# Ordering of the chained PSUM-to-SBUF sums in the Strassen-Winograd q/k/conv projections on the Vector engine

A Trainium2 kernel in raw Bass, reviewed for correctness before it was run.

## The reference

~~~python
import math
import jax
import jax.numpy as jnp
from jax import lax
import numpy as np
D_MODEL = 1024
BATCH = 1
SEQ = 2048
DEPTH = 1
D_MIX = D_MODEL
D_MLSTM = D_MIX // 2
N_MLSTM_HEADS = 4
MLSTM_HEAD_DIM = D_MLSTM // N_MLSTM_HEADS
D_CONV = D_MIX - D_MLSTM
CONV_WIDTH = 3
CHUNK = 64
FORGET_BIAS_LO = 3.0
FORGET_BIAS_HI = 6.0
N_GROUPS = 4
EXPERTS_PER_GROUP = 8
N_EXPERTS = N_GROUPS * EXPERTS_PER_GROUP
TOP_K = 2
D_FF_EXPERT = D_MODEL // 2
MOE_BLOCK = 128
RMS_EPS = 1e-6
F_OFF = 4 * D_MLSTM + N_MLSTM_HEADS
D_PROJ = 4 * D_MLSTM + 2 * N_MLSTM_HEADS + 3 * D_CONV
SPLIT_POINTS = (
    D_MLSTM,
    2 * D_MLSTM,
    3 * D_MLSTM,
    4 * D_MLSTM,
    4 * D_MLSTM + N_MLSTM_HEADS,
    4 * D_MLSTM + 2 * N_MLSTM_HEADS,
    4 * D_MLSTM + 2 * N_MLSTM_HEADS + D_CONV,
    4 * D_MLSTM + 2 * N_MLSTM_HEADS + 2 * D_CONV,
)
kernel_name = "hymba_mlstm_shortconv_hmoe_block"
def rms_norm(x, g):
    xf = x.astype(jnp.float32)
    y = xf * lax.rsqrt(jnp.mean(xf * xf, axis=-1, keepdims=True) + RMS_EPS)
    return (y * g.astype(jnp.float32)).astype(x.dtype)
def mlstm_chunkwise(q, k, v, log_i, log_f):
    b_sz, s_len, n_h, d_h = q.shape
    n_c = s_len // CHUNK
    def to_chunks(t):
        return t.reshape(b_sz, n_c, CHUNK, n_h, d_h).transpose(0, 3, 1, 2, 4)
    def gate_chunks(t):
        return t.reshape(b_sz, n_c, CHUNK, n_h).transpose(0, 3, 1, 2)
    qc, kc, vc = to_chunks(q), to_chunks(k), to_chunks(v)
    li, lf = gate_chunks(log_i), gate_chunks(log_f)
    b_cum = jnp.cumsum(lf, axis=-1)
    g_tot = b_cum[..., -1]
    a_end = g_tot[..., None] - b_cum + li
    m_loc = jnp.max(a_end, axis=-1)
    def step(carry, xs):
        c_st, n_st, m_st = carry
        k_c, v_c, a_c, g_c, ml_c = xs
        m_new = jnp.maximum(g_c + m_st, ml_c)
        decay = jnp.exp(g_c + m_st - m_new)
        w = jnp.exp(a_c - m_new[..., None])
        c_new = decay[..., None, None] * c_st + jnp.einsum('bhl,bhle,bhld->bhed', w, v_c, k_c)
        n_new = decay[..., None] * n_st + jnp.einsum('bhl,bhld->bhd', w, k_c)
        return (c_new, n_new, m_new), (c_st, n_st, m_st)
    init = (
        jnp.zeros((b_sz, n_h, d_h, d_h), jnp.float32),
        jnp.zeros((b_sz, n_h, d_h), jnp.float32),
        jnp.zeros((b_sz, n_h), jnp.float32),
    )
    xs = (
        jnp.moveaxis(kc, 2, 0),
        jnp.moveaxis(vc, 2, 0),
        jnp.moveaxis(a_end, 2, 0),
        jnp.moveaxis(g_tot, 2, 0),
        jnp.moveaxis(m_loc, 2, 0),
    )
    _, (c_prev, n_prev, m_prev) = lax.scan(step, init, xs)
    c_prev = jnp.moveaxis(c_prev, 0, 2)
    n_prev = jnp.moveaxis(n_prev, 0, 2)
    m_prev = jnp.moveaxis(m_prev, 0, -1)
    causal = jnp.tril(jnp.ones((CHUNK, CHUNK), dtype=bool))
    d_log = b_cum[..., :, None] - b_cum[..., None, :] + li[..., None, :]
    d_log = jnp.where(causal, d_log, -jnp.inf)
    inter_log = b_cum + m_prev[..., None]
    m_t = jnp.maximum(inter_log, jnp.max(d_log, axis=-1))
    scores = jnp.einsum('bhcld,bhcjd->bhclj', qc, kc) * jnp.exp(d_log - m_t[..., None])
    w_inter = jnp.exp(inter_log - m_t)
    num = jnp.einsum('bhclj,bhcje->bhcle', scores, vc) + w_inter[..., None] * jnp.einsum(
        'bhced,bhcld->bhcle', c_prev, qc)
    den = jnp.sum(scores, axis=-1) + w_inter * jnp.einsum('bhcd,bhcld->bhcl', n_prev, qc)
    h = num / jnp.maximum(jnp.abs(den), jnp.exp(-m_t))[..., None]
    return h.transpose(0, 2, 3, 1, 4).reshape(b_sz, s_len, n_h, d_h)
def short_gated_conv(gate_b, gate_c, xin, conv_w):
    u = gate_c * xin
    up = jnp.pad(u, ((0, 0), (CONV_WIDTH - 1, 0), (0, 0)))
    s_len = u.shape[1]
    z = conv_w[0] * up[:, 0:s_len] + conv_w[1] * up[:, 1:s_len + 1] + conv_w[2] * up[:, 2:s_len + 2]
    return gate_b * z
def hier_moe(h, w_group, b_group, w_expert, b_expert, w_gate, w_up, w_down):
    n_tok, d = h.shape
    hf = h.astype(jnp.float32)
    group_logits = hf @ w_group.astype(jnp.float32) + b_group.astype(jnp.float32)
    group_prob = jax.nn.softmax(group_logits, axis=-1)
    g_sel = jnp.argmax(group_logits, axis=-1)
    p_g = jnp.take_along_axis(group_prob, g_sel[:, None], axis=1)[:, 0]
    exp_logits = (hf @ w_expert.astype(jnp.float32) + b_expert.astype(jnp.float32)).reshape(
        n_tok, N_GROUPS, EXPERTS_PER_GROUP)
    in_group = jnp.take_along_axis(exp_logits, g_sel[:, None, None], axis=1)[:, 0]
    top_val, top_idx = lax.top_k(in_group, TOP_K)
    top_w = jax.nn.softmax(top_val, axis=-1) * p_g[:, None]
    expert_id = g_sel[:, None] * EXPERTS_PER_GROUP + top_idx
    nk = n_tok * TOP_K
    flat_e = expert_id.reshape(nk).astype(jnp.int32)
    flat_tok = jnp.repeat(jnp.arange(n_tok, dtype=jnp.int32), TOP_K)
    flat_w = top_w.reshape(nk).astype(h.dtype)
    counts = jnp.bincount(flat_e, length=N_EXPERTS)
    starts = jnp.cumsum(counts) - counts
    padded = ((counts + MOE_BLOCK - 1) // MOE_BLOCK) * MOE_BLOCK
    pends = jnp.cumsum(padded)
    pstarts = pends - padded
    order = jnp.argsort(flat_e)
    sorted_e = flat_e[order]
    rank = jnp.arange(nk, dtype=jnp.int32) - starts[sorted_e]
    dest = pstarts[sorted_e] + rank
    n_blocks = -(-nk // MOE_BLOCK) + N_EXPERTS
    cap = n_blocks * MOE_BLOCK
    buf_tok = jnp.zeros((cap,), jnp.int32).at[dest].set(flat_tok[order])
    buf_w = jnp.zeros((cap,), h.dtype).at[dest].set(flat_w[order])
    block_start = jnp.arange(n_blocks, dtype=jnp.int32) * MOE_BLOCK
    block_e = jnp.clip(jnp.searchsorted(pends, block_start, side='right'), 0, N_EXPERTS - 1)
    xb = h[buf_tok].reshape(n_blocks, MOE_BLOCK, d)
    def expert_block(args):
        x_blk, e = args
        a = x_blk @ w_gate[e]
        u = x_blk @ w_up[e]
        return (jax.nn.silu(a) * u) @ w_down[e]
    yb = lax.map(expert_block, (xb, block_e)).reshape(cap, d)
    return jnp.zeros((n_tok, d), h.dtype).at[buf_tok].add(buf_w[:, None] * yb)
def hybrid_layer(x, norm_mix, w_in, b_in, conv_w, w_out, norm_ffn,
                 w_group, b_group, w_expert, b_expert, w_gate, w_up, w_down):
    b_sz, s_len, d = x.shape
    hn = rms_norm(x, norm_mix)
    proj = hn @ w_in + b_in
    q, k, v, o, ig, fg, cb, cc, cx = jnp.split(proj, SPLIT_POINTS, axis=-1)
    heads = (b_sz, s_len, N_MLSTM_HEADS, MLSTM_HEAD_DIM)
    qf = q.astype(jnp.float32).reshape(heads) * (MLSTM_HEAD_DIM ** -0.5)
    kf = k.astype(jnp.float32).reshape(heads)
    vf = v.astype(jnp.float32).reshape(heads)
    log_i = ig.astype(jnp.float32)
    log_f = jax.nn.log_sigmoid(fg.astype(jnp.float32))
    h_m = mlstm_chunkwise(qf, kf, vf, log_i, log_f).reshape(b_sz, s_len, D_MLSTM)
    y_m = (jax.nn.sigmoid(o.astype(jnp.float32)) * h_m).astype(x.dtype)
    y_c = short_gated_conv(cb, cc, cx, conv_w)
    x = x + jnp.concatenate([y_m, y_c], axis=-1) @ w_out
    hn2 = rms_norm(x, norm_ffn)
    moe = hier_moe(hn2.reshape(b_sz * s_len, d), w_group, b_group, w_expert, b_expert,
                   w_gate, w_up, w_down)
    return x + moe.reshape(b_sz, s_len, d)
def setup_inputs(seed: int = 0) -> dict:
    key = jax.random.key(seed)
    ks = jax.random.split(key, 16)
    nrm = jax.random.normal
    x = nrm(ks[0], (BATCH, SEQ, D_MODEL), jnp.float32)
    norm_mix = 1.0 + 0.02 * nrm(ks[1], (DEPTH, D_MODEL), jnp.float32)
    w_in = nrm(ks[2], (DEPTH, D_MODEL, D_PROJ), jnp.float32) * (D_MODEL ** -0.5)
    b_in = 0.01 * nrm(ks[3], (DEPTH, D_PROJ), jnp.float32)
    b_in = b_in.at[:, F_OFF:F_OFF + N_MLSTM_HEADS].add(
        jnp.linspace(FORGET_BIAS_LO, FORGET_BIAS_HI, N_MLSTM_HEADS, dtype=jnp.float32))
    conv_w = nrm(ks[4], (DEPTH, CONV_WIDTH, D_CONV), jnp.float32) * (CONV_WIDTH ** -0.5)
    w_out = nrm(ks[5], (DEPTH, D_MIX, D_MODEL), jnp.float32) * (D_MIX ** -0.5)
    norm_ffn = 1.0 + 0.02 * nrm(ks[6], (DEPTH, D_MODEL), jnp.float32)
    w_group = nrm(ks[7], (DEPTH, D_MODEL, N_GROUPS), jnp.float32) * (D_MODEL ** -0.5)
    b_group = 0.01 * nrm(ks[8], (DEPTH, N_GROUPS), jnp.float32)
    w_expert = nrm(ks[9], (DEPTH, D_MODEL, N_EXPERTS), jnp.float32) * (D_MODEL ** -0.5)
    b_expert = 0.01 * nrm(ks[10], (DEPTH, N_EXPERTS), jnp.float32)
    w_gate = nrm(ks[11], (DEPTH, N_EXPERTS, D_MODEL, D_FF_EXPERT), jnp.float32) * (D_MODEL ** -0.5)
    w_up = nrm(ks[12], (DEPTH, N_EXPERTS, D_MODEL, D_FF_EXPERT), jnp.float32) * (D_MODEL ** -0.5)
    w_down = nrm(ks[13], (DEPTH, N_EXPERTS, D_FF_EXPERT, D_MODEL), jnp.float32) * (D_FF_EXPERT ** -0.5)
    norm_final = 1.0 + 0.02 * nrm(ks[14], (D_MODEL,), jnp.float32)
    return {
        'x': x, 'norm_mix': norm_mix, 'w_in': w_in, 'b_in': b_in, 'conv_w': conv_w,
        'w_out': w_out, 'norm_ffn': norm_ffn, 'w_group': w_group, 'b_group': b_group,
        'w_expert': w_expert, 'b_expert': b_expert, 'w_gate': w_gate, 'w_up': w_up,
        'w_down': w_down, 'norm_final': norm_final,
    }
def reference(x, norm_mix, w_in, b_in, conv_w, w_out, norm_ffn, w_group, b_group,
              w_expert, b_expert, w_gate, w_up, w_down, norm_final):
    for l in range(DEPTH):
        x = hybrid_layer(x, norm_mix[l], w_in[l], b_in[l], conv_w[l], w_out[l], norm_ffn[l],
                         w_group[l], b_group[l], w_expert[l], b_expert[l],
                         w_gate[l], w_up[l], w_down[l])
    return rms_norm(x, norm_final)
_drawn_inputs = setup_inputs
def setup_inputs(seed=0):
    import zlib
    import numpy as np
    out = dict(_drawn_inputs(seed))
    spreads = {}
    factors = {'b_group': 6.146, 'b_expert': 4.629, 'norm_final': 8.26, 'norm_ffn': 2.729}
    for name, (base, spread) in spreads.items():
        noise = np.random.default_rng([zlib.crc32(name.encode()), seed]).standard_normal(out[name].shape)
        drawn = base * np.exp(spread * noise) if base else spread * noise
        out[name] = jnp.asarray(drawn.astype(out[name].dtype))
    for name, factor in factors.items():
        out[name] = (out[name] * factor).astype(out[name].dtype)
    return out
~~~

## The kernel before

This version failed with a data race:

~~~text
RaceCondition: Single-core race (core 0)
READ(qT) without proper synchronization with prior op WRITE(qT) which is DVE instruction #31, but this READ is only synchronized with DVE instructions through #28.
Prior Instruction I-7080 : DVE TensorTensor out=[dt.float32@qT_set+1536:[[2048, 128], [1, 256]]] in=[dt.float32@ps_proj_set+512:[[1024, 128], [1, 256]], dt.float32@qT_set+1536:[[2048, 128], [1, 256]]] op=AluOpType.add  update:S[sums_out]++1
Current Instruction I-7120 : DVE TensorScalarPtr out=[dt.float32@qT_set+1536:[[2048, 128], [1, 256]]] in=[dt.float32@ps_proj_set+256:[[1024, 128], [1, 256]], dt.float32@by_channel_set+11:[[48, 128], [1, 1]], dt.float32@qT_set+1536:[[2048, 128], [1, 256]]] op0=AluOpType.add reverse0=False op1=AluOpType.add reverse1=False apply_transpose=False is_tensor_scalar_addr=False is_scalar_tensor_tensor=True is_tensor_tensor_scan=False negate_second_output=False  update:S[sums_out]++1
~~~

Parts that the change does not touch are left out, as marked.

~~~python
import math
from contextlib import ExitStack
import concourse.bass as bass
from concourse import mybir
P = 128
F32 = mybir.dt.float32
I32 = mybir.dt.int32
ALU = mybir.AluOpType
ACT = mybir.ActivationFunctionType
AX = mybir.AxisListType
H = 4
CW = 3
NG, EG = 4, 8
CAP = 160
EPS = 1e-6
NEG = -1e30
def build(nc, x, xT_d, w_slots, channel_d, bias_d, w_out, w_router, late_d, gfin_d, w_gu, w_dn, out):
    _, S, D = x.shape
    NE, FF = w_gu.shape[0], w_dn.shape[1] * 256
    DM = D // 2
    DH = DM // H
    KT = D // P
    NTILE = S // P
    CT = 4
    TB = CT * P
    NB = S // TB
    MT = DM // P
    FT = FF // P
    GATES = 4 * DM
    CONV = GATES + 2 * H
    WC = 256
    WG = WC + 2 * H
    SLOTS_B = 14
    E1 = DH + 1
    OVMAX = (2 * S) // CAP
    OVS = 5
    OVG = OVMAX // OVS
    R1 = CAP - P
    TQ = P // R1
    TC = D // TQ
    NR = NG + NE
    QS = float(DH) ** -0.5
# ... lines 43 to 45 left out
    hn2_d = nc.dram_tensor("hn2_rows", (S + CAP, D), F32, kind="Internal").ap()
    x2_d = nc.dram_tensor("x2_rows", (S + CAP, D), F32, kind="Internal").ap()
    over_d = nc.dram_tensor("over_slots", (OVMAX * CAP + P, 2), F32, kind="Internal").ap()
    with ExitStack() as ctx:
        sems = {}
        def S_(name):
            if name not in sems:
                sems[name] = ctx.enter_context(nc.semaphore(name))
            return sems[name]
        def sb(name, shape, dt=F32):
            return ctx.enter_context(nc.sbuf_tensor(name, shape, dt))
        PROJ = ctx.enter_context(nc.psum_tensor("ps_proj", [P, 2, 512], F32))
        SC = ctx.enter_context(nc.psum_tensor("ps_scores", [P, 512], F32))
        RB = ctx.enter_context(nc.psum_tensor("ps_rows", [P, 512], F32))
        NUM = ctx.enter_context(nc.psum_tensor("ps_num", [P, 2, 512], F32))
        STA = ctx.enter_context(nc.psum_tensor("ps_state", [P, 2, 512], F32))
        NBANK = [SC, RB]
        NCOL = KT + 5 * MT + CW * MT + KT
# ... lines 64 to 116 left out
        NWS = KT // 2
# ... lines 118 to 127 left out
        JT = 2 * CT
# ... lines 129 to 176 left out
        NU = len(uses)
# ... lines 178 to 180 left out
        KH, TH = KT // 2, TB // 2
        SPLIT = ["q", "q", "k", "k", "cc", "cx", "cb", "cc", "cx", "cb"]
        NS, RUN = len(SPLIT), 4
        weights_of = [0, 1, 2, 3, 8, 9, 10, 11, 12, 13]
        def later(s, x_, h):
            y_ = 1 - x_
            return [(y_, [(s, 6, 0, True), (s, 5, 1, False)], [(s, "u2", 0), (s, "u4", 1)]),
                    (x_, [(s, 2, h, False), (s, 7, 1 - h, True)], [(s, "c11", h), (s, "c22", 1 - h), (s, "u3", 1 - h)]),
                    (y_, [(s, 3, 0, True), (s, 4, 1, False)], [(s, "c12", 0), (s, "c21", 1)])]
        def single(s, x_):
# ... lines 191 to 199 left out
        RQ = len(rounds)
        rounds += single(4, 0) + pair(5, 0) + pair(7, 1) + single(9, 0)
        NR_ = len(rounds)
# ... lines 203 to 205 left out
        NPART, NSUM = len(parts_of), len(sums_of)
        part_no = {p: n + 1 for n, p in enumerate(parts_of)}
        sum_no = {p: n + 1 for n, p in enumerate(sums_of)}
        def part_end(b, s, i):
            return b * NPART + part_no[s, i]
        def summed(b, s, name):
            return b * NSUM + sum_no[s, name]
        def emptied_round(b, r):
            s, name, h = rounds[r][2][-1]
            return summed(b, s, name)
        def target(s, m, t):
            kind = SPLIT[s]
# ... lines 218 to 236 left out
        NCONST = 2
        NRC = 13 + TQ
        OG = 5
# ... lines 240 to 337 left out
        def _(pe):
# ... lines 339 to 422 left out
            for b in range(NB):
# ... lines 424 to 463 left out
                for c in range(CT):
                    q = b * CT + c
                    cs = slice(c * P, (c + 1) * P)
                    if c == 0:
                        pe.wait_ge(S_("sums_out"), summed(b, RUN - 1, "c21"))
                    pe.wait_ge(S_("state_ready"), q + 1)
                    for h in range(H):
# ... lines 471 to 538 left out
            GU = [PROJ[:, 0, :], PROJ[:, 1, :], SC[:], RB[:]]
            YM = [STA[:, 1, :], NUM[:, 0, :]]
            YT = NUM[:, 1, 0:TC]
# ... lines 542 to 606 left out
        def _(act):
# ... lines 608 to 625 left out
            with act.Fori(0, NB) as b:
# ... lines 627 to 653 left out
                WCOL, ACOL, MCOL = CT * H, 0, 4 * CT * H
# ... lines 655 to 963 left out
        def _(dve):
# ... lines 965 to 973 left out
                    dve.scalar_tensor_tensor(out=hnT[:, k, :], in0=hnT[:, k, :], scalar=gmix[:, k:k + 1], in1=RB[:],
                                             op0=ALU.mult, op1=ALU.mult).then_inc(S_("hnT_ready"), 1)
            dve.wait_ge(S_("masks_ready"), 1)
            norm_diagonals(0)
            dve.wait_ge(S_("by_channel_loaded"), 16)
            for half in range(2):
                norm_scaled(0, half)
            def x_sums(b, which):
                b11, b12 = hnT[:, 0:KH, 0:TH], hnT[:, 0:KH, TH:TB]
                b21, b22 = hnT[:, KH:KT, 0:TH], hnT[:, KH:KT, TH:TB]
                ready = S_("xsum_ready")
                if 1 in which:
                    dve.wait_ge(S_("hnT_ready"), (b + 1) * KT)
                    dve.tensor_tensor(xsum[0], b12, b11, ALU.subtract).then_inc(ready, 1)
                    dve.wait_ge(ready, b * 4 + 1)
                    dve.tensor_tensor(xsum[1], b22, xsum[0], ALU.subtract).then_inc(ready, 1)
                if 3 in which:
                    dve.tensor_tensor(xsum[2], b22, b12, ALU.subtract).then_inc(ready, 1)
                    dve.wait_ge(ready, b * 4 + 2)
                    dve.tensor_tensor(xsum[3], b21, xsum[1], ALU.subtract).then_inc(ready, 1)
            x_sums(0, (1, 3))
            dve.sem_inc(S_("state_ready"), 1)
            def logits(g, t):
                dve.wait_ge(S_("logits_done"), g + 1)
                dve.wait_ge(S_("rs2_ready"), g + 1)
                dve.scalar_tensor_tensor(out=lg[:, t, :], in0=STA[:, 0, 0:NR], scalar=st2[:, t % 2, 1:2], in1=brt,
                                         op0=ALU.mult, op1=ALU.add).then_inc(S_("logits_emptied"), 1)
            def area(at, *shape):
                n = 1
                for d_ in shape:
                    n *= d_
                v = picks[:, at:at + n]
                if len(shape) == 2:
                    v = v.rearrange("p (a b) -> p a b", b=shape[1])
                if len(shape) == 3:
                    v = v.rearrange("p (a b c) -> p a b c", b=shape[1], c=shape[2])
                return v
            T = CT
            ex = area(0, T, NG + 1)
            gmax = area(20, T, 1)
            pmax = area(24, T, 1)
            v1 = area(28, T, 1)
            v2 = area(32, T, 1)
            ohg = area(36, T, NG)
            pick = area(52, T, NG)
            se = area(68, T, EG)
            oh1 = area(100, T, EG)
            oh2 = area(132, T, EG)
            pk8 = area(164, T, EG)
            both = area(384, T, NE)
            gl, el = lg[:, :, 0:NG], lg[:, :, NG:NR]
            m_ = [masks[:, j * CT * NE:(j + 1) * CT * NE].rearrange("p (t e) -> p t e", t=CT) for j in range(2)]
            rt = S_("route_step")
            NSTEP = 48
            mk = masks.rearrange("p (i e) -> p i e", e=NE)
            pr = prods.rearrange("p (i e) -> p i e", e=NE)
            tw3 = tok_w.rearrange("p (i v e) -> p i v e", v=2, e=NE)
            o4 = order[:, EG - NG:EG].unsqueeze(1).broadcast_to([P, T, NG])
            o8 = order[:].unsqueeze(1).broadcast_to([P, T, EG])
            def group(tile, r):
                return tile[:, bass.ds(r, 1), :].rearrange("p o n -> p (o n)")
            class Steps:
                def __init__(self, r, n):
                    self.r, self.n = r, n
                def then(self, ins):
                    self.n += 1
                    ins.then_inc(rt, 1)
                    dve.wait_ge(rt, self.r * NSTEP + self.n)
            def first_of_max(st, oh, pk, val, mx, od_):
                w = list(oh.shape)
                st.then(dve.tensor_tensor(pk, val, mx.broadcast_to(w), ALU.is_ge))
                st.then(dve.tensor_tensor(pk, pk, od_, ALU.mult))
                st.then(dve.tensor_reduce(pmax, pk, AX.X, ALU.max))
                st.then(dve.tensor_tensor(oh, pk, pmax.broadcast_to(w), ALU.is_equal))
            def route_groups(r):
                st = Steps(r, 0)
                dve.wait_ge(S_("logits_emptied"), r * CT)
                st.then(dve.tensor_reduce(gmax, gl, AX.X, ALU.max))
                st.then(dve.tensor_tensor(ex[:, :, 0:NG], gl, gmax.broadcast_to([P, T, NG]), ALU.subtract))
                first_of_max(st, ohg, pick, gl, gmax, o4)
                return st.n
            def route_first(r, n):
                st = Steps(r, n)
                b4 = prods[:, 0:T * NE].rearrange("p (t e g) -> p t e g", t=T, g=NG)
                el4 = el.rearrange("p t (g e) -> p t e g", g=NG)
                for t in range(T):
                    i_ = dve.tensor_tensor(b4[:, t], el4[:, t], ohg[:, t].unsqueeze(1).broadcast_to([P, EG, NG]), ALU.mult)
                st.then(i_)
                st.then(dve.tensor_reduce(se, b4, AX.X, ALU.add))
                st.then(dve.tensor_reduce(v1, se, AX.X, ALU.max))
                first_of_max(st, oh1, pk8, se, v1, o8)
                return st.n
            def route_second(r, n):
                st = Steps(r, n)
                st.then(dve.scalar_tensor_tensor(out=se, in0=oh1, scalar=NEG, in1=se, op0=ALU.mult, op1=ALU.add))
                st.then(dve.tensor_reduce(v2, se, AX.X, ALU.max))
                first_of_max(st, oh2, pk8, se, v2, o8)
                st.then(dve.tensor_tensor(ex[:, :, NG:NG + 1], v2, v1, ALU.subtract))
                dve.sem_inc(S_("route_exp_in"), 1)
                return st.n
            def route_masks(r, n):
                st = Steps(r, n)
                for mm_, oh in zip(m_, (oh1, oh2)):
                    for g in range(NG):
                        i_ = dve.tensor_tensor(mm_[:, :, g * EG:(g + 1) * EG], oh,
                                               ohg[:, :, g:g + 1].broadcast_to([P, T, EG]), ALU.mult)
                st.then(i_)
                st.then(dve.tensor_tensor(both, m_[0], m_[1], ALU.add))
                return st.n
            def route_counts(r, n):
                st = Steps(r, n)
                st.then(dve.tensor_copy(before[:, 0], before[:, CT]))
                for t in range(CT):
                    st.then(dve.tensor_tensor(before[:, t + 1], before[:, t], both[:, t], ALU.add))
                dve.sem_inc(S_("mask_ready"), 1)
                return st.n
            def route_weights(r, n):
                st = Steps(r, n)
                wj = group(weight, r).rearrange("p (j t) -> p j t", j=2)
                dve.wait_ge(S_("route_exp"), r)
                st.then(dve.tensor_reduce(pmax, ex[:, :, 0:NG], AX.X, ALU.add))
                st.then(dve.tensor_scalar(v1, ex[:, :, NG:NG + 1], 1.0, None, ALU.add))
                st.then(dve.tensor_tensor(v2, v1, pmax, ALU.mult))
                st.then(dve.reciprocal(wj[:, 0].unsqueeze(2), v2))
                st.then(dve.tensor_tensor(wj[:, 1].unsqueeze(2), ex[:, :, NG:NG + 1], wj[:, 0].unsqueeze(2), ALU.mult))
                return st.n
            def route_rows(r, n):
                st = Steps(r, n)
                st.then(dve.tensor_tensor(tw3[:, :, 0], mk, group(tokp, r).unsqueeze(2).broadcast_to([P, JT, NE]), ALU.mult))
                st.then(dve.tensor_tensor(tw3[:, :, 1], mk, group(weight, r).unsqueeze(2).broadcast_to([P, JT, NE]),
                                          ALU.mult))
                return st.n
            def route_expert(r, n):
                st = Steps(r, n)
                st.then(dve.tensor_tensor(pr, mk, eidx[:].unsqueeze(1).broadcast_to([P, JT, NE]), ALU.mult))
                st.then(dve.tensor_reduce(group(expert, r).unsqueeze(2), pr, AX.X, ALU.add))
                return st.n
            def route_place(r, n):
                st = Steps(r, n)
                dve.wait_ge(S_("ranks_done"), r)
                st.then(dve.tensor_tensor(prods.rearrange("p (j n) -> p j n", j=2), masks.rearrange("p (j n) -> p j n", j=2),
                                          SC[:, 0:CT * NE].unsqueeze(1).broadcast_to([P, 2, CT * NE]), ALU.mult))
                st.then(dve.tensor_reduce(group(rank, r).unsqueeze(2), pr, AX.X, ALU.add))
                return st.n
            def route_hot(r, n):
                st = Steps(r, n)
                for j in range(2):
                    dve.wait_ge(S_(f"x2_stored{j}"), 32 * r)
                dve.wait_ge(S_("hn2T_done"), 2 * CT * r)
                for j in range(2):
                    i_ = dve.tensor_tensor(hot[j], slot_no[:].unsqueeze(1).broadcast_to([P, CT, CAP]),
                                           group(rank, r)[:, j * CT:(j + 1) * CT].unsqueeze(2).broadcast_to([P, CT, CAP]),
                                           ALU.is_equal)
                st.then(i_)
                dve.sem_inc(S_("hot_ready"), 1)
                return st.n
            def route_added(r):
                dve.wait_ge(S_("table_done"), r)
                dve.tensor_tensor(tab[:], tab[:], RB[0:2 * NE, 0:CAP], ALU.add).then_inc(S_("table_added"), 1)
            dve.sem_inc(rt, NSTEP)
            dve.wait_ge(S_("route_consts"), NRC)
            dve.scalar_tensor_tensor(out=pad[:, 1:2], in0=jcol[:], scalar=-float(R1), in1=pad[:, 0:1], op0=ALU.mult,
                                     op1=ALU.add).then_inc(S_("pad_step"), 1)
            dve.wait_ge(S_("pad_step"), 1)
            dve.tensor_scalar(pad[:, 1:2], pad[:, 1:2], float(P), None, ALU.add).then_inc(S_("pad_step"), 1)
            dve.wait_ge(S_("pad_step"), 2)
            with dve.Fori(0, NB) as b:
                def done(n):
                    dve.wait_ge(S_("proj_done"), b * NU + n + 1)
                    return PROJ[:, n % 2, :]
                E = S_("bank_emptied")
                def sums(r):
                    bank, parts, reads = rounds[r]
                    s, i, h, new = parts[-1]
                    Q = S_("sums_out")
                    dve.wait_ge(S_("part_done"), part_end(b, s, i))
                    for s, name, h in reads:
                        ps = PROJ[:, bank, h * TH:(h + 1) * TH]
                        b0, b1 = part_bias(s, 0), part_bias(s, 1)
                        c11, c12, c21, c22 = [target(s, m, t) for m in range(2) for t in range(2)]
                        if name == "p1":
                            dve.tensor_copy(c11, ps).then_inc(Q, 1)
                        if name == "u2":
                            dve.wait_ge(Q, summed(b, s, "p1"))
                            dve.tensor_tensor(c21, ps, c11, ALU.add).then_inc(Q, 1)
                        if name == "u4":
                            dve.wait_ge(Q, summed(b, s, "u2"))
                            dve.tensor_tensor(c12, ps, c21, ALU.add).then_inc(Q, 1)
                        if name == "c11":
                            dve.tensor_scalar(c11, ps, b0, None, ALU.add).then_inc(Q, 1)
                        if name == "c22":
                            dve.wait_ge(Q, summed(b, s, "u4"))
                            dve.scalar_tensor_tensor(out=c22, in0=ps, scalar=b1, in1=c12, op0=ALU.add, op1=ALU.add
                                                     ).then_inc(Q, 1)
                        if name == "u3":
                            dve.tensor_tensor(c21, ps, c21, ALU.add).then_inc(Q, 1)
                        if name == "c12":
                            dve.scalar_tensor_tensor(out=c12, in0=ps, scalar=b0, in1=c12, op0=ALU.add, op1=ALU.add
                                                     ).then_inc(Q, 1)
                        if name == "c21":
                            dve.scalar_tensor_tensor(out=c21, in0=ps, scalar=b1, in1=c21, op0=ALU.add, op1=ALU.add
                                                     ).then_inc(Q, 1)
                steps = 0
                for r in range(RQ):
                    sums(r)
                    with dve.If(b > 0):
                        if r == 3:
                            logits(b * CT - 1, CT - 1)
                            steps = route_groups(b)
                        if r == 4:
                            steps = route_first(b, steps)
                        if r == 5:
                            steps = route_second(b, steps)
                        if r == 6:
                            steps = route_masks(b, steps)
                        if r == 7:
                            steps = route_counts(b, steps)
                        if r == 8:
                            steps = route_weights(b, steps)
                        if r == 9:
                            steps = route_rows(b, steps)
                        if r == 10:
                            steps = route_expert(b, steps)
                        if r == 11:
                            steps = route_place(b, steps)
                        if r == 12:
                            steps = route_hot(b, steps)
                            dve.sem_inc(rt, NSTEP - steps)
                def gate_o(s, t):
                    dve.wait_ge(S_("exp_o_ready"), b * 2 * CT + s * CT + t + 1)
                    half = og[:, t, s * WC:(s + 1) * WC]
                    dve.tensor_scalar(half, half, 1.0, None, ALU.add).then_inc(S_("og_step"), 1)
                    dve.wait_ge(S_("og_step"), b * 4 * CT + 2 * (s * CT + t) + 1)
                    dve.reciprocal(half, half).then_inc(S_("og_step"), 1)
                def v_evac(s, tiles=range(CT)):
                    for t in tiles:
                        ps = done(number[("v", (s, t))])
                        dve.tensor_tensor(vx[:, t, 2 * s:2 * s + 2, 0:DH],
                                          ps[:, 0:WC].rearrange("p (h d) -> p h d", h=2),
                                          bvo[:, 0, s * WC:(s + 1) * WC].rearrange("p (h d) -> p h d", h=2),
                                          ALU.add).then_inc(E, 1)
                dve.wait_ge(S_("biases_loaded"), 16)
                for s in range(2):
                    for t in range(CT):
                        ps = done(number[("o", (s, t))])
                        if s == 1:
                            dve.tensor_tensor(gt[:, t, :], ps[:, WC:WG], bgt, ALU.add
                                              ).then_inc(S_("gates_ready"), 1)
                        dve.tensor_tensor(og[:, t, s * WC:(s + 1) * WC], ps[:, 0:WC], bvo[:, 1, s * WC:(s + 1) * WC],
                                          ALU.add).then_inc(E, 1)
                        if s == 0 and t == CT - 1:
                            with dve.If(b > 0):
                                route_added(b)
                for t in range(CT):
                    v_evac(0, (t,))
                    gate_o(0, t)
                gate_o(1, 0)
                step = S_("row_step")
                dve.wait_ge(S_("soft_step"), 3 * b + 3)
                dve.scalar_tensor_tensor(out=rows[7][:, :], in0=RB[0:H, :], scalar=0.0, in1=rows[6][:, :],
                                         op0=ALU.min, op1=ALU.subtract).then_inc(step, 1)
                dve.tensor_copy(mp[:, 0:1], mp[:, CT:CT + 1]).then_inc(step, 1)
                dve.wait_ge(step, 7 * b + 2)
                dve.tensor_tensor_scan(rows[0][:, :], cmask[:], rows[7][:, :], 0.0, ALU.mult, ALU.add
                                       ).then_inc(step, 1)
                dve.tensor_tensor_scan(rows[1][:, :], rows[7][:, :], SC[0:H, :], mp[:, 0:1], ALU.add, ALU.max
                                       ).then_inc(step, 1)
                v_evac(1, (0,))
                dve.wait_ge(step, 7 * b + 4)
                dve.tensor_tensor(rows[2][:, :], SC[0:H, :], rows[0][:, :], ALU.subtract
                                  ).then_inc(S_("rows_a_ready"), 1)
                dve.tensor_tensor(rows[3][:, :], rows[0][:, :], rows[1][:, :], ALU.subtract
                                  ).then_inc(S_("rows_m_ready"), 1)
                r3 = rows[3][:, :].rearrange("h (c t) -> h c t", c=CT)
                m3 = rows[1][:, :].rearrange("h (c t) -> h c t", c=CT)
                dve.tensor_copy(mp[:, 1:CT + 1], m3[:, :, P - 1:P].rearrange("h c o -> h (c o)")).then_inc(step, 1)
                dve.wait_ge(S_("rows_a_ready"), b + 1)
                dve.wait_ge(S_("rows_m_ready"), b + 1)
                dve.wait_ge(step, 7 * b + 5)
                r_end = r3[:, :, P - 1:P]
                dve.tensor_tensor(dm[:], r_end.rearrange("h c o -> h (c o)"), mp[:, 0:CT], ALU.add
                                  ).then_inc(S_("dm_ready"), 1)
                dve.tensor_tensor(rows[4][:, :].rearrange("h (c t) -> h c t", c=CT),
                                  rows[2][:, :].rearrange("h (c t) -> h c t", c=CT),
                                  r_end.broadcast_to([H, CT, P]), ALU.add).then_inc(S_("rows_w_ready"), 1)
                v_evac(1, (1,))
                dve.wait_ge(S_("decay_ready"), b + 1)
                idb = ident[0:H, 0:H].unsqueeze(1).broadcast_to([H, CT, H])
                dve.tensor_tensor(dg[:, 0], dm[:].unsqueeze(2).broadcast_to([H, CT, H]), idb, ALU.mult
                                  ).then_inc(step, 1)
                dve.tensor_tensor(dg[:, 1], mp[:, 0:CT].unsqueeze(2).broadcast_to([H, CT, H]), idb, ALU.mult
                                  ).then_inc(step, 1)
                dve.wait_ge(step, 7 * b + 7)
                dve.sem_inc(S_("diag_ready"), 1)
                gate_o(1, 1)
                v_evac(1, (2,))
                gate_o(1, 2)
                v_evac(1, (3,))
                gate_o(1, 3)
                dve.wait_ge(S_("cols_done"), b + 1)
                dve.tensor_copy(cols[:], STA[:, 0, 0:5 * CT * H]).then_inc(S_("cols_ready"), 1)
                dve.wait_ge(S_("cols_ready"), b + 1)
                dve.tensor_copy(uu[:, :, 0:2], uu[:, :, TB:TB + 2]).then_inc(S_("halo_ready"), 1)
                dve.wait_ge(S_("halo_ready"), b + 1)
                EM, DC = 2 * CT * H, 3 * CT * H
                def gate_u(m):
                    s = RUN + 1 + 3 * (m // 2)
                    dve.wait_ge(S_("sums_out"), summed(b, s, "c21" if m % 2 else "c12"))
                    dve.tensor_tensor(uu[:, m, 2:TB + 2], uu[:, m, 2:TB + 2], cc[:, m % 2, :], ALU.mult
                                      ).then_inc(S_("u_ready"), 1)
                def taps(m):
                    z = S_("conv_step")
                    v = 3 * (b * MT + m)
                    y = yT[:, MT + m, :]
                    dve.wait_ge(S_("u_ready"), b * MT + m + 1)
                    dve.tensor_scalar(y, uu[:, m, 0:TB], cwc[:, 0, m:m + 1], None, ALU.mult).then_inc(z, 1)
                    for j in (1, 2):
                        dve.wait_ge(z, v + j)
                        dve.scalar_tensor_tensor(out=y, in0=uu[:, m, j:TB + j], scalar=cwc[:, j, m:m + 1],
                                                 in1=y, op0=ALU.mult, op1=ALU.add).then_inc(z, 1)
                def gated(m):
                    s = RUN + 2 + 3 * (m // 2)
                    y = yT[:, MT + m, :]
                    dve.wait_ge(S_("conv_step"), 3 * (b * MT + m) + 3)
                    dve.wait_ge(S_("sums_out"), summed(b, s, "c21" if m % 2 else "c12"))
                    dve.tensor_tensor(y, y, cc[:, m % 2, :], ALU.mult).then_inc(S_("conv_ready"), 1)
                sums(RQ)
                for c in range(CT):
                    q = b * CT + c
                    cs = slice(c * P, (c + 1) * P)
                    dve.wait_ge(S_("scores_done"), q + 1)
                    dve.tensor_tensor(arg[:], RB[:].rearrange("p (h t) -> p h t", h=H),
                                      cneg[:].unsqueeze(1).broadcast_to([P, H, P]), ALU.add
                                      ).then_inc(S_("arg_ready"), 1)
                    dve.wait_ge(S_("wint_ready"), q + 1)
                    dve.tensor_tensor(qw[:], qT[:, :, cs], wint[:], ALU.mult).then_inc(S_("qw_ready"), 1)
                    dve.wait_ge(S_("decays_ready"), q + 1)
                    dve.tensor_tensor(arg[:], SC[:].rearrange("p (h t) -> p h t", h=H), arg[:], ALU.mult
                                      ).then_inc(S_("probs_ready"), 1)
                    at = RQ + 1 + 5 * c
                    sums(at)
                    if c == 1:
                        gate_u(0)
                    sums(at + 1)
                    if c == 1:
                        gate_u(1)
                    if c == 3:
                        gate_u(2)
                        gate_u(3)
                    dve.wait_ge(S_("num_done"), q + 1)
                    nv = NUM[:, :, 0:2 * E1].rearrange("p a (h e) -> p a h e", h=2)
                    d = S_("den_step")
                    dv = nv[:, :, :, DH:E1].rearrange("p a h o -> p a (h o)")
                    d0 = den[:, 0, :].rearrange("p (a h) -> p a h", a=2)
                    em = cols[:, EM + c * H:EM + (c + 1) * H].rearrange("p (a h) -> p a h", a=2)
                    dve.scalar_tensor_tensor(out=d0, in0=dv, scalar=-1.0, in1=em, op0=ALU.mult, op1=ALU.max
                                             ).then_inc(d, 1)
                    dve.wait_ge(d, 3 * q + 1)
                    dve.tensor_tensor(d0, dv, d0, ALU.max).then_inc(d, 1)
                    dve.wait_ge(d, 3 * q + 2)
                    dve.reciprocal(den[:, 1, :], den[:, 0, :]).then_inc(d, 1)
                    dve.wait_ge(d, 3 * q + 3)
                    dve.wait_ge(S_("og_step"), (b + 1) * 4 * CT)
                    if c > 0:
                        dve.wait_ge(S_("ynT_done"), q)
                    else:
                        dve.wait_ge(S_("over_cleared"), 16)
                    for h in range(H):
                        i_ = dve.scalar_tensor_tensor(out=yn[:, h * P:(h + 1) * P],
                                                      in0=nv[:, h // 2, h % 2, 0:DH], scalar=den[:, 1, h:h + 1],
                                                      in1=og[:, c, h * P:(h + 1) * P], op0=ALU.mult, op1=ALU.mult)
                    i_.then_inc(S_("yn_ready"), 1)
                    dve.wait_ge(S_("update_done"), q + 1)
                    dve.wait_ge(S_("state_ready"), q + 1)
                    for h in range(H):
                        o = DC + c * H + h
                        i_ = dve.scalar_tensor_tensor(out=cst[:, h, :], in0=cst[:, h, :], scalar=cols[:, o:o + 1],
                                                      in1=STA[:, h // 2, (h % 2) * E1:(h % 2 + 1) * E1],
                                                      op0=ALU.mult, op1=ALU.add)
                    i_.then_inc(S_("state_ready"), 1)
                    if c in (1, 3):
                        taps(c - 1)
                    sums(at + 2)
                    if c in (1, 3):
                        taps(c)
                    sums(at + 3)
                    sums(at + 4)
                    if c == 1:
                        gated(0)
                        gated(1)
                    if c == 3:
                        sums(at + 5)
                        gated(2)
                        gated(3)
                dve.wait_ge(S_("consts_loaded"), 16 * NCONST)
                with dve.If(b < 1):
                    for k in range(KT):
                        i_ = dve.tensor_scalar(wrt[:, k, :], wrt[:, k, :], gffn_c[:, k:k + 1], None, ALU.mult)
                    i_.then_inc(S_("wrt_ready"), 1)
                for t in range(CT):
                    g = b * CT + t
# ... lines 1375 to 1456 left out
            SHIFT = S + 1 - OVMAX * CAP
# ... lines 1458 to 1521 left out
def _packed(i):
    import numpy as np
    P = 128
# ... lines 1525 to 1554 left out
def kernel(**inputs):
# ... lines 1556 to 1560 left out
    for name, a in _packed({k: np.asarray(v) for k, v in inputs.items()}).items():
        a = np.ascontiguousarray(a)
        arrays[f"in_{name}"] = a
        args.append(nc.dram_tensor(f"in_{name}", a.shape, mybir.dt.from_np(a.dtype), kind="ExternalInput").ap())
    b, s, d = inputs["x"].shape
    out = nc.dram_tensor("out_rows", (b, s + CAP, d), F32, kind="ExternalOutput").ap()
# ... lines 1567 to 1570 left out
~~~

## The change

The projections to q, k and the three convolution inputs are computed from seven half-size products per split. The Vector engine combines the products in place in the target tiles as the two PROJ banks fill. This revision makes the last sum of the `c21` quadrant wait on `sums_out` for the intermediate `u3` that it reads, in those splits that have a `u3`. The Vector engine's own read-after-write is then ordered by a semaphore, like the other links of the chain.

~~~diff
--- before.py
+++ after.py
@@ -1170,8 +1170,10 @@
                         if name == "c12":
                             dve.scalar_tensor_tensor(out=c12, in0=ps, scalar=b0, in1=c12, op0=ALU.add, op1=ALU.add
                                                      ).then_inc(Q, 1)
                         if name == "c21":
+                            if (s, "u3") in sum_no:
+                                dve.wait_ge(Q, summed(b, s, "u3"))
                             dve.scalar_tensor_tensor(out=c21, in0=ps, scalar=b1, in1=c21, op0=ALU.add, op1=ALU.add
                                                      ).then_inc(Q, 1)
                 steps = 0
                 for r in range(RQ):
~~~

## The check

The check is the build for the chip, then a run in the instruction-level simulator with its race detector on. The run must end, and the outputs must be finite and agree with the reference within bounds. The ways it can end:

A. it passes
B. a data race: two accesses to the same memory (SBUF, PSUM or DRAM) that nothing orders, a PSUM bank conflict among them
C. a semaphore race: a wait that different increments can meet, or an increment or clear that is not ordered with a wait and can change what the wait sees
D. deadlock or hang: instructions wait on each other for ever, whether the build finds the cycle, the simulator stops, or the run times out
E. NaN or inf turns up in an output or on the way
F. wrong values: finite, but they differ from the reference by more than the check allows
G. a read of memory that was never written or still holds another tile's data, or an access out of bounds
H. the build refuses the kernel: no space, an operand or instruction that the hardware rules do not allow, or a check of the builder such as low-precision accumulation
I. the chip stops the program with an error

## The review, before the run

**The reported race.** In `later`, the middle round reads `c11`, `c22`, `u3` and the last round reads `c12`, `c21`. `u3` writes `c21` in place, and the final `c21` reads it back. The last wait on `sums_out` before it was `c22`'s on `u4`. Numbering back from the report, `u4` is #28, `c11` #29, `c22` #30, `u3` #31, so "through #28" fits. The new `dve.wait_ge(Q, summed(b, s, "u3"))` covers #31.

**Can the new wait hang?** `u3` is issued one round earlier on the same in-order engine. Of the sums, only `c12` lies between, and `sums` issues rounds in ascending order: `RQ`, then `RQ+1+5*c` to `+4`, then `at + 5 = RQ+21`. That makes 22 rounds, which matches 4+7+7+4. In the shown code only the Vector engine increments `sums_out`, in `sum_no` order. The target is reached without anything later.

**The guard.** `sum_no` is indexed by `(s, name)`, so the membership test has the right key. Some splits appear to have no `u3`: the first of a pair can keep product 7 in PSUM and add product 4 there. Its `c21` then reads `u2`, which `u4`'s wait covers. The earlier run passed split 0 and stopped at split 1 (`qT_set+1536` is m=1, t=0).

**The other links of the chain.**
- `u2` waits for `p1`, and `u4` waits for `u2`.
- `c22` waits for `u4`. That also orders `u3`'s read of `u2` and `c12`'s read of `u4`.
- `c11` overwrites `p1`, already ordered by `u2`'s wait.
- `c12` overwrites what `c22` read. This is same-engine write-after-read, which the detector let through before it reached `c21`.

**Algebra.** `xsum` holds T1, T2, T3 and minus T4. The sums give C11=P1+P2, C12=U4+P3, C22=U4+P7 and C21=U3+P4', all correct for Winograd. Halves agree with the parts: 6@0/5@1, 2@h/7@1-h, 3@0/4@1.

**PSUM bits.** `(s,2,h,False)` accumulates before `(s,7,1-h,True)` clears the bank's written-bits. `(s,5,1,False)` follows the clearing product 6, so it overwrites. This agrees with the Trainium skill's PSUM page, where a first matmul clears bits over the bank and leaves the data.

**Bank reuse.** `emptied_round` takes the round's last read, so both readers of a half are done when the count arrives. The `sums` wait is on the round's last part. The PE side is not shown.

**Consumers.**
- PE waits `summed(b, RUN - 1, "c21")` before scores, which covers all of q and k. The `qw` read follows `scores_done`, so it is ordered transitively.
- `gate_u(0)` sits after round RQ+6 and before RQ+7, where split 6 may begin overwriting `cc[0]`. `gate_u(1)` follows RQ+7.
- `gate_u(2)` and `gate_u(3)` follow RQ+17. Split 9 starts at RQ+18.
- `gated` follows the last round of its `cb` split both times.
- `taps` counts three increments per m, and its waits match. The halo copy precedes all `cx` sums of the block.

**Route steps.** The counts add up to 39 of `NSTEP`=48. The remainder is added with `sem_inc`.

**Least trusted place.** The hidden first half of `pair` serves splits 0, 2, 5 and 7. `gate_u(0)` waits only for `c12` of split 5, so that split's `c11` must be numbered earlier. `later` uses that order, and the placement of the gates suggests it here too. Beyond it, everything after split 1 of block 0 was never reached by the previous run, so the PE interleaving and the values are unproven. The shown code gives no conflict.

**Chances.** A 66%, B 13%, C 2%, D 6%, E 2%, F 8%, G 1%, H 1%, I 1%.

Forecast: A

## The result

The version failed with a data race.

~~~text
RaceCondition: Single-core race (core 0)
WRITE(cc) without proper synchronization with prior op READ(cc) which is DVE instruction #129, but this WRITE is only synchronized with DVE instructions through #128.
Prior Instruction I-7661 : DVE TensorTensor wait:S[sums_out]>=R[DVE_tmp_7658] out=[dt.float32@uu_set+2:[[2056, 128], [1, 512]]] in=[dt.float32@uu_set+2:[[2056, 128], [1, 512]], dt.float32@cc_set:[[1024, 128], [1, 512]]] op=AluOpType.mult  update:S[u_ready]++1
Current Instruction I-7666 : DVE TensorCopy out=[dt.float32@cc_set:[[1024, 128], [1, 256]]] in=[dt.float32@ps_proj_set+768:[[1024, 128], [1, 256]]]  update:S[sums_out]++1
~~~

## The repair

A later version passed the same check. Against the failing version:

~~~diff
--- before.py
+++ after.py
@@ -1145,18 +1145,22 @@
                 def sums(r):
                     bank, parts, reads = rounds[r]
                     s, i, h, new = parts[-1]
                     Q = S_("sums_out")
                     dve.wait_ge(S_("part_done"), part_end(b, s, i))
                     for s, name, h in reads:
                         ps = PROJ[:, bank, h * TH:(h + 1) * TH]
                         b0, b1 = part_bias(s, 0), part_bias(s, 1)
                         c11, c12, c21, c22 = [target(s, m, t) for m in range(2) for t in range(2)]
+                        if name in ("p1", "u2") and s in (6, 9):
+                            dve.wait_ge(S_("u_ready"), b * MT + (1 if s == 6 else 3) + (name == "u2"))
+                        if name in ("p1", "u2") and s == 7:
+                            dve.wait_ge(S_("conv_ready"), b * MT + 1 + (name == "u2"))
                         if name == "p1":
                             dve.tensor_copy(c11, ps).then_inc(Q, 1)
                         if name == "u2":
                             dve.wait_ge(Q, summed(b, s, "p1"))
                             dve.tensor_tensor(c21, ps, c11, ALU.add).then_inc(Q, 1)
                         if name == "u4":
                             dve.wait_ge(Q, summed(b, s, "u2"))
                             dve.tensor_tensor(c12, ps, c21, ALU.add).then_inc(Q, 1)
                         if name == "c11":
~~~

## Why

**Two inputs share one buffer.** `SPLIT` lists splits 4, 5 and 6 as `"cc"`, `"cx"` and `"cb"`. `gate_u` multiplies `uu[:, m, 2:TB + 2]` by `cc[:, m % 2, :]`, so it consumes the values of split 4. `gated` waits for split `RUN + 2` = 6 and reads the same `cc[:, m % 2, :]`, so the sums of split 6 are written into `cc` too. Each of them must wait until the `gate_u` that reads the part of `cc` it writes has finished.

**The two instructions in the report.** The prior one multiplies `uu_set+2`, 512 wide, by `cc_set` at offset 0. That is `gate_u(0)`, which the code issues only in the `c == 1` trip, between `sums(at)` and `sums(at + 1)`. The current one is a `TensorCopy` from `ps_proj_set+768` (bank 1, half 1) into the first 256 columns of `cc_set`. The only `tensor_copy` in `sums` is the `p1` branch, writing `c11`. With `at` = RQ+6, it is split 6's `p1`, in `sums(at + 1)`, round RQ+7.

**Why nothing orders them.** `gate_u(0)` increments `u_ready`. In the Vector code shown, only `taps` waits on `u_ready`, and `taps(0)` comes after `sums(at + 1)`. The `p1` branch has no wait of its own. What precedes it is `dve.wait_ge(S_("part_done"), part_end(b, s, i))`, which tells of the PE's products. The report shows that this does not reach #129. The gate's own wait, for `c12` of split 5, can cover only instructions before the gate, which fits "only synchronized with DVE instructions through #128". So #129 may still be reading `cc` as far as any semaphore says.

**Relation to the change.** The added `u3` wait did its work: the run passed the earlier place on `qT`. The `cc` hazard lies in lines that the change does not touch, and the earlier run stopped before it.

**The repair.** MT is 4, and `gate_u` increments `u_ready` once per m in the order 0 to 3. For split 6 and `p1` the new target is `b * MT + 1`, that is 4b+1, the increment of `gate_u(0)`. The copy now starts only after the multiply has completed. This is a real ordering and cures the reported race. It cannot block, because `gate_u(0)` stands earlier on the same engine.

The other new waits follow the same pattern:
- `u2` of split 6 waits for 4b+2, which is `gate_u(1)`.
- Split 9 waits for 4b+3 and 4b+4.
- Split 7 waits for `conv_ready` at 4b+1 and 4b+2, which are `gated(0)` and `gated(1)`.

No run shows whether these are needed. Split 9 starts at RQ+18, and `dve.wait_ge(d, 3*q + 1)` already waits on a Vector instruction issued after `gate_u(2)` and `gate_u(3)`, so its two waits look redundant. The smallest repair the report supports is the split 6 `p1` wait alone (not run).

**What stays open.** `c12` overwrites what `c22` read, with no wait on `c22` shown between them, and neither the earlier run, nor this one, nor the repaired one reported it. `c12` also reads that place itself, while the `p1` copy does not. Whether that is why the detector treats them differently is not settled.

## On a chip

Nothing shown settles whether a chip would give wrong values. The Trainium skill's VectorE page measures stale data only for a same-engine read after a write, and says that the next op can start early when it is not held. For a write after a read across two instructions it gives no measurement, and the code and the report show only that no wait on the gate's completion stood between the two.

## The review in hindsight

The review named the right pair and closed it by position alone: "`gate_u(0)` sits after round RQ+6 and before RQ+7, where split 6 may begin overwriting `cc[0]`." Code order on the Vector engine was taken as synchronization. Yet the report being repaired was itself about two Vector instructions in code order.

The excuse came earlier: "This is same-engine write-after-read, which the detector let through before it reached `c21`." That case was real, but `c12` is an in-place update that reads the location it overwrites. The `p1` branch, `dve.tensor_copy(c11, ps)`, is a plain overwrite, and nothing showed that such a write would pass.

The code would have shown the gap. The `p1` branch has no wait of its own, and in the Vector code shown `u_ready` is waited on only in `taps`, which comes after the round. A list of each reader of `cc`, its semaphore and the next writer's wait leaves split 6's `p1` with none. The review did give B 13% and said that all code after split 1 of block 0 had not been reached, but it put its least trust in the numbering of split 5 instead.

## What to carry to other kernels

When a race is repaired by one wait on an in-order engine, go on to every other reuse of a buffer on that engine: the detector stopped at the first race, and the next one was in untouched code. Check a plain overwrite after a read on the same engine as strictly as a read after a write: name the semaphore of the reader, or of a later compute instruction on that engine, and the line on which the writer waits for it, directly or transitively, or the explicit drain between the two. Being later in the code did not count here. That one in-place overwrite went unreported does not show that a plain one will.
